# A change to a kernel

A Trainium2 kernel in raw Bass. Each change is traced through the code before it is run; then its result is given, and at the end why.

## The inputs

From the reference program:

~~~python
D_MODEL = 1024
BATCH = 1
SEQ = 1024
DEPTH = 1
DEC_BATCH = 8
DEC_SEQ = 8
PAST_LEN = 8192
PAGE_SIZE = 128
H_A = 4
DK_A = D_MODEL // 16
DV_A = D_MODEL // 8
GATE_RANK = 16
GATE_NORM = 16.0
H_B = 4
DK_B = D_MODEL // 8
DV_B = D_MODEL // 8
D_FF = -(-8 * D_MODEL // (3 * 256)) * 256
CHUNK = 32
EPS = 1e-6
SPLIT_SIZES = (H_A * DK_A, H_A * DK_A, H_A * DV_A, H_A * DV_A, GATE_RANK,
               H_B * DK_B, H_B * DK_B, H_B * DV_B, H_B * DV_B)
D_IN = sum(SPLIT_SIZES)
kernel_name = "hymba_gla_hgrn2_step"
_drawn_inputs = setup_inputs
def setup_inputs(seed: int = 0) -> dict:
    key = jax.random.key(seed)
    ks = jax.random.split(key, 20)
    f32 = jnp.float32
    nrm = lambda k, shape, s: jax.random.normal(k, shape, f32) * s
    return {
        "x_prompt": nrm(ks[0], (BATCH, SEQ, D_MODEL), 1.0),
        "x_sample": nrm(ks[1], (DEC_BATCH, DEC_SEQ, D_MODEL), 1.0),
        "state_gla": nrm(ks[2], (DEPTH, DEC_BATCH, H_A, DK_A, DV_A), 2.0),
        "state_hgrn": nrm(ks[3], (DEPTH, DEC_BATCH, H_B, DK_B, DV_B), 0.5),
        "norm_mix": 1.0 + nrm(ks[4], (DEPTH, D_MODEL), 0.02),
        "w_in": nrm(ks[5], (DEPTH, D_MODEL, D_IN), D_MODEL ** -0.5),
        "w_a2": nrm(ks[6], (DEPTH, GATE_RANK, H_A * DK_A), GATE_RANK ** -0.5),
        "b_a": nrm(ks[7], (DEPTH, H_A * DK_A), 0.01),
        "lb_param": nrm(ks[8], (DEPTH + 1, H_B * DK_B), 1.0),
        "onorm_a": 1.0 + nrm(ks[9], (DEPTH, DV_A), 0.02),
        "onorm_b": 1.0 + nrm(ks[10], (DEPTH, DV_B), 0.02),
        "w_o": nrm(ks[11], (DEPTH, D_MODEL, D_MODEL), D_MODEL ** -0.5),
        "norm_ffn": 1.0 + nrm(ks[12], (DEPTH, D_MODEL), 0.02),
        "w1": nrm(ks[13], (DEPTH, D_MODEL, D_FF), D_MODEL ** -0.5),
        "w3": nrm(ks[14], (DEPTH, D_MODEL, D_FF), D_MODEL ** -0.5),
        "w2": nrm(ks[15], (DEPTH, D_FF, D_MODEL), D_FF ** -0.5),
        "norm_final": 1.0 + nrm(ks[16], (D_MODEL,), 0.02),
    }
def setup_inputs(seed=0):
    import zlib
    import numpy as np
    out = dict(_drawn_inputs(seed))
    spreads = {}
    factors = {'b_a': 8.0, 'onorm_a': 6.138, 'onorm_b': 6.118, 'norm_ffn': 4.385, 'norm_final': 2.863}
    for name, (base, spread) in spreads.items():
        noise = np.random.default_rng([zlib.crc32(name.encode()), seed]).standard_normal(out[name].shape)
        drawn = base * np.exp(spread * noise) if base else spread * noise
        out[name] = __import__('jax').numpy.asarray(drawn.astype(out[name].dtype))
    for name, factor in factors.items():
        out[name] = (out[name] * factor).astype(out[name].dtype)
    return out
~~~

## The kernel

This version passes the check below. Parts that the changes do not touch are left out, as marked.

~~~python
from contextlib import ExitStack
import concourse.bass as bass
from concourse import mybir
F32 = mybir.dt.float32
F32R = mybir.dt.float32r
U32 = mybir.dt.uint32
ACT = mybir.ActivationFunctionType
ALU = mybir.AluOpType
P = 128
D = 1024
KT_D = D // P
SEQ = 1024
HALF = 512
SB, ST = 8, 8
NS = SB * ST
NTOK = SEQ + NS
HA, KA = 4, 64
HB = 4
NH = HA + HB
NH_0 = NH - 2
V = 128
RANK = 16
RANK2 = 2 * RANK
SLOTS = HA // 2 + HB
DFF = 2816
GROUPS = DFF // 256
CH = 32
SC = 128
# ... lines 29 to 34 left out
L_SIZE = KT_D * RANK2
# ... lines 36 to 38 left out
HALF_UNITS = O0_UNIT + O_UNITS
F0_UNIT = 2 * HALF_UNITS
A_TILES = 2 * (A_UNITS + G_UNITS)
QT, KTL, GT = 0, SLOTS, 2 * SLOTS
FT = KTL + HA // 2
# ... lines 44 to 50 left out
V_GMIX, V_GFFN, V_BA, V_LB, V_ONA, V_ONB, V_ALL = 0, 8, 16, 18, 26, 27, 28
PLACE = [4, 5, 6, 7, 0, 1, 2, 3, 8]
FF_CHUNKS = [(0, 384), (384, 384), (768, 320)]
# ... lines 54 to 61 stand in the diff
S_ORDER = [4, 5, 2, 3, 0, 1]
S_PLACES = [[0, 2, 1, 3], [4, 5, 6, 7]]
G_COLS = [[(0, 256), (256, 256 + NS)], [(0, HALF)]]
G_PIECES = [[(2, 4, 2, 2), (0, 3, 2, 4), (0, 3, 2, 4), (0, 3, 1, 0)],
# ... lines 66 to 68 left out
def g_pieces(h, c, at):
    done = sum(sum(G_PIECES[h][m]) for m in range(c)) + sum(G_PIECES[h][c][:at])
    return range(done, done + G_PIECES[h][c][at])
def g_piece(h, n):
    part = n % 2
    q = n // 2 % len(G_COLS[h])
    g, ft = divmod(n // 2 // len(G_COLS[h]), 2)
# ... lines 76 to 81 left out
def o_place(h, r, t):
    if t == 4:
        return (0, 1)[r % 2], 0
    banks = [(4, 5), (1, 6), (5, 2), (1, 0)][r] if h == 0 else [(4, 5), (6, 7)][r % 2]
# ... lines 86 to 92 left out
def build(nc, x_prompt, x_sample, state_gla, state_hgrn, wstream_a, wstream_l, wstream_b, wstream_f,
          consts, pvec, w_a2, norm_final,
          y_prompt, y_sample, new_gla_p, new_hgrn_p, new_gla_s, new_hgrn_s):
    with ExitStack() as ctx:
        def sem(name):
            return ctx.enter_context(nc.semaphore(name))
        def tensor(scope, name, shape, dt=F32):
# ... lines 100 to 108 stand in the diff
        ms = small[:, 0:9]
        ms2 = small[:, 87:88]
# ... lines 111 to 120 left out
        p_main = tensor(mix, "p_main", [P, NSC, A_TILES, SC])
# ... lines 122 to 124 left out
        val = tensor(mix, "val", [P, 5, NH * V])
# ... lines 126 to 130 left out
        h_hi = tensor(hscope, "h_hi", [P, KT_D, HALF + NS], F32R)
        h_lo = tensor(hscope, "h_lo", [P, KT_D, HALF + NS], F32R)
# ... lines 133 to 143 left out
        xscope = ExitStack()
        tensor(xscope, "p_main_place", [P, NSC * A_TILES * SC + 2 * NH * NS])
# ... lines 146 to 163 stand in the diff
        lr_t = [x_res[0:RANK2, 6, 0:HALF + NS], val[0:RANK2, 4, 0:HALF]]
        az_s = x_res[:, 7, 0:2 * NS].rearrange("p (a t) -> p a t", a=2)
        az_m = att[:].rearrange("p g n t -> p (g n t)").rearrange("p (c a t) -> p c a t", c=NSC, a=2)
        s_state = x_res[:, 0:SLOTS, :].rearrange("p s (b v) -> p s b v", b=SB)
# ... lines 168 to 176 left out
        k_place = [p_main[:, c, KTL + 2:KTL + 6, :] for c in range(NSC)]
# ... lines 178 to 183 stand in the diff
        m32 = con[:, C_M32:C_M32 + SLOTS * SC]
        m8 = p_samp[:, GT:GT + SLOTS, :].rearrange("p a t -> p (a t)")
        smask = con[0:NS, C_SMASK:C_SMASK + NS].bitcast(U32)
        bmask = con[0:NS, C_BMASK:C_BMASK + SB]
# ... lines 188 to 197 left out
        half_done = sem("weights_hi_first_half")
# ... lines 199 to 205 stand in the diff
        lb_e, lb_v = sem("lb_exp"), sem("lb_vector")
        eps_set = sem("eps_set")
        sq_done, lnms_done = sem("squares_done"), sem("ln_mean_done")
        rs_done, xn_done = sem("rstd_done"), sem("xn_done")
        tr_done, th_done, tl_done = sem("transposed"), sem("turned_hi"), sem("turned_lo")
        hi_done, lo_done, used = sem("weights_hi"), sem("weights_lo"), sem("unit_used")
# ... lines 212 to 242 left out
        ms_dve = sem("last_squares_added")
        oe_dve = sem("output_pairs_added")
# ... lines 245 to 250 stand in the diff
        block = ctx.enter_context(nc.Block())
# ... lines 252 to 254 left out
        def _(sp):
            def load_pair(p):
                for t in (2 * p, 2 * p + 1):
                    sp.dma_start(x_res[:, PLACE[t], :], x_prompt[t * P:(t + 1) * P, :]).then_inc(
                        x_ld[p] if t else x0_ld, 16)
            load_pair(0)
            sp.dma_start(con[:, 0:C_M32], consts[:, 0:C_M32]).then_inc(id_ld, 16)
            sp.dma_start(raw0[:], wstream_a[0]).then_inc(raw0_ld, 16)
            sp.dma_start(pv[:], pvec).then_inc(pv_ld, 16)
            load_pair(1)
            sp.dma_start(x_res[0:NS, 8, :], x_sample).then_inc(x_ld[2], 16)
# ... lines 266 to 351 left out
                    load_o(u0, 3)
# ... lines 353 to 366 stand in the diff
                    sp.dma_start(y_sample, x_res[0:NS, 8, :]).then_inc(out_st, 16)
                elif n < 8:
                    sp.dma_start(y_prompt[t * P:(t + 1) * P, :], x_res[:, PLACE[t], :]).then_inc(out_st, 16)
                else:
                    for q in range(2):
                        sp.wait_ge(yf_done, n + 1 + q)
                        cols = slice(512 * q, 512 * (q + 1))
                        sp.dma_start(y_prompt[t * P:(t + 1) * P, cols], x_res[:, PLACE[t], cols]).then_inc(out_st, 16)
            sp.wait_ge(out_st, 2 * 16 * NH + 16 * 10)
        def act_copies_before(u):
            h, r = divmod(u, HALF_UNITS)
            return G0_UNIT * h + min(r, G0_UNIT)
        def slot_of(u):
            return u % 2 if u < F0_UNIT else (u - F0_UNIT) % 3
# ... lines 381 to 386 stand in the diff
            nc.gpsimd.memset(fac[:], 1.0).then_inc(ones_fac, 1)
            nc.gpsimd.memset(state[:], 0.0).then_inc(zero_state, 1)
            for h in range(2):
                pool.wait_ge(lo_done, HALF_UNITS * h + L_UNIT + 1)
                s = slot_of(HALF_UNITS * h + L_UNIT)
                hi, lo = (w[s][:, 0:L_SIZE].rearrange("p (k n) -> p k n", k=KT_D)[:, :, RANK:RANK2]
                          for w in (whi, wlo))
                nc.gpsimd.tensor_copy(hi, lo).then_inc(paired, 1)
                pool.wait_ge(ev_v, HALF_UNITS * h + L_UNIT + 3)
                pool.wait_ge(ev_a, 2 + act_copies_before(HALF_UNITS * h + L_UNIT))
                parts = [p_main[:, :, 0:2, :]] + ([p_samp[:, 0:2, :]] if h == 0 else [])
# ... lines 398 to 450 left out
                if h == 0:
                    pool.wait_ge(s_on, 1)
# ... lines 453 to 478 stand in the diff
            main, samp = stage_parts(n)[:2]
            first = main[0][0]
# ... lines 481 to 484 left out
        def first_tiles(group):
            main, samp = stage_parts(0)[:2]
            return (main + [samp])[2 * group:2 * group + 2]
        def sum_place(C, g, samp=False):
# ... lines 489 to 495 left out
        def turns_in(h, r):
            return [k for part in turns_at(h, r) for k in (part if r >= 2 else [part])]
        def s_tiles(g, first=0):
# ... lines 499 to 504 stand in the diff
        def _(act):
            act.preload_act_table_set("natural_log_exp_and_others")
            def split_hi(u):
# ... lines 508 to 510 left out
                else:
                    act.wait_ge(raw0_ld, 16 * max(u, 1))
                if u >= 2:
                    act.wait_ge(used, u - 1)
                s = slot_of(u)
                first = 0
                if u in IN_HALVES:
                    first = 1024
                    nc.scalar.activation(whi[s][:, 0:first], raw_of(u)[:, 0:first], ACT.Copy).then_inc(half_done, 1)
# ... lines 520 to 588 left out
            def fold(scratch):
                nc.scalar.activation(scratch, x_res[NS:P, 8, :], ACT.Copy).then_inc(fold_act, 1)
# ... lines 591 to 662 left out
            for h in range(2):
# ... lines 664 to 827 left out
                if h == 0:
# ... lines 829 to 841 left out
                    nc.scalar.activation(pr_att[:, :, 0, :], s_gate, ACT.Copy).then_inc(oh_act, 1)
                else:
                    squares(2)
                    for r in range(O_UNITS):
                        if r:
                            split_hi(u0 + O0_UNIT + r + 1)
                        for k in turns_in(1, r):
# ... lines 849 to 870 stand in the diff
            squares(3)
# ... lines 872 to 907 stand in the diff
        @block.vector
        def _(dve):
            def split_lo(u):
# ... lines 911 to 913 left out
                if u in IN_HALVES:
                    first = 1024
                    dve.wait_ge(half_done, IN_HALVES.index(u) + 1)
                    nc.vector.tensor_tensor(wlo[s][:, 0:first], raw_of(u)[:, 0:first],
                                            whi[s][:, 0:first].bitcast(F32), ALU.subtract)
                dve.wait_ge(hi_done, u + 1)
                nc.vector.tensor_tensor(wlo[s][:, first:size], raw_of(u)[:, first:size],
                                        whi[s][:, first:size].bitcast(F32), ALU.subtract).then_inc(lo_done, 1)
# ... lines 922 to 957 left out
            def fold(count, scratch):
                dve.wait_ge(fold_act, count)
                nc.vector.tensor_tensor(x_res[0:NS, 8, :], x_res[0:NS, 8, :], scratch, ALU.add).then_inc(fold_dve, 1)
# ... lines 961 to 1077 left out
            for h in range(2):
# ... lines 1079 to 1293 left out
                if h == 0:
# ... lines 1295 to 1331 left out
                    nc.vector.tensor_tensor(pr_att[:, :, 1, :], s_gate, pr_att[:, :, 0, :].bitcast(F32),
                                            ALU.subtract).then_inc(ol_dve, 1)
                else:
                    for r in range(O_UNITS):
# ... lines 1336 to 1342 left out
                        dve.wait_ge(used, u + 1)
# ... lines 1344 to 1346 left out
            def lo_of(slot, raw, count):
# ... lines 1348 to 1374 stand in the diff
                dve.wait_ge(rsf, n + 1)
                for a, b in ([(0, D)] if n < 8 else [(0, 512), (512, D)]):
# ... lines 1377 to 1410 stand in the diff
            scale(3)
            scale(3, 1)
# ... lines 1413 to 1426 stand in the diff
                nc.tensor.matmul(out, a_hi, b_hi, start=first, stop=False)
                nc.tensor.matmul(out, a_hi, b_lo, start=False, stop=False)
                return nc.tensor.matmul(out, a_lo, b_hi, start=False, stop=last)
            def both(out, a, b_hi, b_lo, first, last):
                nc.tensor.matmul(out, a, b_hi, start=first, stop=False)
                return nc.tensor.matmul(out, a, b_lo, start=False, stop=last)
            def first_turn(p, kk):
                pe.wait_ge(xn_done, 2 * p + 2)
# ... lines 1435 to 1464 left out
            for h in range(2):
# ... lines 1466 to 1845 left out
                else:
# ... lines 1847 to 1857 left out
                    for r in range(2, O_UNITS):
                        o_tile(r, 4)
                        for t in range(4):
                            o_tile(r, t)
                            for k in turns_at(1, r)[t]:
# ... lines 1863 to 1877 stand in the diff
                a, b = slice(ft * P, (ft + 1) * P), slice(col, col + w)
                for k in range(first, end):
                    last = three(ps[:, 2 * (st % 2) + 1, 0:w], w3_hi[:, k, a], w3_lo[:, k, a],
                                 f_hi[:, k, b], f_lo[:, k, b], k == 0, k == KT_D - 1)
                if end == KT_D:
# ... lines 1883 to 1910 stand in the diff
            w1_step(0)
            w1_step(1)
            pe.wait_ge(lo_done, F0_UNIT + 2)
            pe.wait_ge(ev_v, F0_UNIT + 2)
# ... lines 1915 to 1918 left out
            for k in range(4, KT_D + 1):
# ... lines 1920 to 1934 stand in the diff
    w_in = f["w_in"][0]
# ... lines 1936 to 1940 left out
    def unit(w, rows, first, cols):
        part = w[:, first:first + cols]
# ... lines 1943 to 1953 left out
    wstream_f = np.stack([part for i in range(GROUPS) for part in (
        unit(w1, D, 256 * i, 256), unit(w3, D, 256 * i, 256), unit(w2[256 * i:256 * (i + 1)], 256, 0, D))])
# ... lines 1956 to 1994 left out
~~~

## The check

Each version is built for the chip and then run in the instruction-level simulator with its race detector on. The run must end, and the outputs must be finite and agree with the reference within bounds. A version can fail by a data race, a semaphore race, a deadlock, NaN or inf, wrong values, a read of memory that it has not written, or a refusal by the build. The simulator fills memory that was never written with NaN and refuses most reads of bytes that still belong to an earlier tile.

## Change 1, to the kernel above

~~~diff
--- before.py
+++ after.py
@@ -54,8 +54,16 @@
 def half_tiles(h):
     tiles = [(PLACE[4 * h + j], P, j * P) for j in range(4)]
     return tiles + [(8, NS, HALF)] if h == 0 else tiles
-OUT_TILES = [0, 1, 2, 3, 4, 5, 8, 6, 7]
-FINAL_TILES = [0, 1, 2, 3, 4, 5, 6, 8, 7]
+FINAL_TILES = [3, 0, 4, 1, 5, 2, 8, 7, 6]
+PAIRS = [(0, 3), (1, 4), (2, 5), (6, 7)]
+A11, A12, S3, A22, S1, S2, S4 = range(7)
+B11, B21, B22, T1, T2, T3, T4 = range(7)
+A21 = S1
+PRODUCTS = [(A11, B11), (S1, T1), (S3, T3), (S2, T2), (A12, B21), (A22, T4), (S4, B22)]
+ADDED = [(0, 0, 0), (1, 1, 0), (2, 0, 1), (4, 0, 0), (5, 1, 0), (6, 0, 1)]
+PAIR_PE, PAIR_DVE, PAIR_ACT = 7, 6, 4
+Y_PE, Y_DVE, Y_ACT = 4 * PAIR_PE + 2, 4 * PAIR_DVE + 2, 4 * PAIR_ACT
+MAIN, REST = slice(0, 384), slice(384, 512)
 ORDER = [0, 2, 4, 5, 1, 3, 6, 7]
 A_PLACES = [(g, at, ORDER[4 * g + at]) for at in (0, 1) for g in (0, 1)]
 B_PLACES = [(g, at, ORDER[4 * g + at]) for g in (0, 1) for at in (2, 3)]
@@ -100,9 +108,13 @@
             return scope.enter_context(nc.sbuf_tensor(name, shape, dt))
         con = tensor(ctx, "con", [P, C_ALL])
         pv = tensor(ctx, "pv", [P, V_ALL])
+        with ExitStack() as later:
+            g_sum = tensor(later, "g_sum", [P, 2, NS], F32R)
         wa2 = tensor(ctx, "wa2", [RANK2, HA * KA])
         x_res = tensor(ctx, "x_res", [P, 9, D])
         raw0 = tensor(ctx, "raw0", [P, 2048])
+        with ExitStack() as scratch:
+            w_all = tensor(scratch, "w_all", [P, 2048])
         whi = [tensor(ctx, f"whi{s}", [P, 2048], F32R) for s in range(2)]
         wlo = [tensor(ctx, f"wlo{s}", [P, 2048], F32R) for s in range(2)]
         small = tensor(ctx, "small", [P, 88])
@@ -146,18 +158,20 @@
         f_xn = tensor(xscope, "f_xn", [P, 3, D])
         xscope.close()
         ffn = ExitStack()
-        raw1 = tensor(ffn, "raw1", [P, 2048])
         yscope = ExitStack()
+        raw1 = tensor(yscope, "raw1", [P, 2048])
         f_xn3 = tensor(yscope, "f_xn3", [P, 4, D])
         yscope.close()
-        whi.append(tensor(ffn, "whi2", [P, 2048], F32R))
-        wlo.append(tensor(ffn, "wlo2", [P, 2048], F32R))
-        gated = tensor(ffn, "gated", [P, 2, 384])
-        nf = tensor(ffn, "nf", [P, D])
-        g_hi = tensor(ffn, "g_hi", [P, 2, SEQ], F32R)
-        g_lo = tensor(ffn, "g_lo", [P, 2, SEQ], F32R)
+        w2_hi = tensor(ffn, "w2_hi", [P, 7, 512], F32R)
+        with ExitStack() as sums:
+            w2_all = tensor(sums, "w2_all", [P, 7, 512])
+        w2_lo = tensor(ffn, "w2_lo", [P, 7, 512], F32R)
+        g_hi = tensor(ffn, "g_hi", [P, 7, 512], F32R)
+        with ExitStack() as sums:
+            g_all = tensor(sums, "g_all", [P, 7, 512])
+        g_lo = tensor(ffn, "g_lo", [P, 7, 512], F32R)
         g_samp = tensor(ffn, "g_samp", [P, 2, 2, NS], F32R)
-        tensor(ffn, "f_gap", [P, 2384])
+        tensor(ffn, "f_gap", [P, 80])
         f_hi = tensor(ffn, "f_hi", [P, KT_D, NTOK], F32R)
         f_lo = tensor(ffn, "f_lo", [P, KT_D, NTOK], F32R)
         ffn.close()
@@ -178,6 +192,11 @@
         s_att = k_place[0].rearrange("p a t -> p (a t)").rearrange("p (n t) -> p n t", n=NH)
         ps = ctx.enter_context(nc.psum_tensor("ps", [P, 8, 512], F32))
         raw_one = p_main[:, NSC - 1].rearrange("p a t -> p (a t)")[:, 0:2048]
+        y_copy = con[:, 0:1024].rearrange("p (s t) -> p s t", s=2)
+        s_all = con[:, 1024:1024 + 3 * NS].rearrange("p (k t) -> p k t", k=3)
+        nf = raw0[:, 0:D]
+        y_junk = raw0[:, D:2 * D]
+        y_fold = w_all[0:NS, 0:D]
         ident = con[:, C_ID:C_ID + P]
         ones = con[:, C_ONE:C_ONE + P]
         causal = con[:, C_CAUSAL:C_CAUSAL + P].bitcast(U32)
@@ -199,7 +218,7 @@
         one_ld = sem("unit_1_loaded")
         paired = sem("low_rank_parts_paired")
         xr_ld = sem("x_reloaded")
-        raw0_ld, raw1_ld = sem("raw0_loaded"), sem("raw1_loaded")
+        raw0_ld = sem("raw0_loaded")
         st_ld = sem("sample_states_loaded")
         nf_ld = sem("norm_final_loaded")
         out_st = sem("outputs_stored")
@@ -245,6 +264,11 @@
         fold_act, fold_dve = sem("sample_upper_copied"), sem("sample_folded")
         step_pe, silu_f, gm_done, gh_done, gl_done = (
             sem("ffn_step_done"), sem("ffn_silu"), sem("ffn_gated"), sem("ffn_g_hi"), sem("ffn_g_lo"))
+        gc_done, gsh_done, gs_done = sem("ffn_g_sums"), sem("ffn_sample_hi"), sem("ffn_sample_lo")
+        w1_used, t_done = sem("ffn_w1_used"), sem("ffn_w2_sums")
+        gss_done = sem("ffn_sample_sum")
+        xt_done, y_act, y_pool = sem("residuals_changed"), sem("ffn_out_copied"), sem("ffn_out_c22")
+        post_pool, post_dve = sem("outputs_changed_back"), sem("last_outputs_changed_back")
         y_pe, y_dve = sem("ffn_out_done"), sem("ffn_out_added")
         sqf, lnf, rsf, yf_done = (
             sem("final_squares"), sem("final_ln_mean"), sem("final_rstd"), sem("final_y"))
@@ -353,14 +377,13 @@
             for part in range(3):
                 sp.wait_ge(lo_done, F0_UNIT + part)
                 sp.dma_start(raw0[:], wstream_f[part]).then_inc(raw0_ld, 16)
-            sp.wait_ge(used, F0_UNIT)
-            sp.dma_start(nf[:], norm_final.partition_broadcast(P)).then_inc(nf_ld, 16)
             with sp.Fori(1, GROUPS) as i:
-                sp.wait_ge(lo_done, i * 3 + F0_UNIT)
-                sp.dma_start(raw0[:], wstream_f[bass.ds(i * 3, 1)].rearrange("u p c -> p (u c)")).then_inc(raw0_ld, 16)
-                sp.dma_start(raw1[:], wstream_f[bass.ds(i * 3 + 1, 1)].rearrange("u p c -> p (u c)")).then_inc(raw1_ld, 16)
-                sp.wait_ge(lo_done, i * 3 + F0_UNIT + 1)
-                sp.dma_start(raw0[:], wstream_f[bass.ds(i * 3 + 2, 1)].rearrange("u p c -> p (u c)")).then_inc(raw0_ld, 16)
+                for part in range(3):
+                    sp.wait_ge(lo_done, i * 3 + (F0_UNIT + part))
+                    sp.dma_start(raw0[:], wstream_f[bass.ds(i * 3 + part, 1)].rearrange("u p c -> p (u c)")
+                                 ).then_inc(raw0_ld, 16)
+            sp.wait_ge(lo_done, GROUPS * 3 + F0_UNIT)
+            sp.dma_start(nf, norm_final.partition_broadcast(P)).then_inc(nf_ld, 16)
             for n, t in enumerate(FINAL_TILES):
                 sp.wait_ge(yf_done, n + 1)
                 if t == 8:
@@ -381,6 +404,26 @@
         IN_HALVES = [0, V0_UNIT, HALF_UNITS + V0_UNIT]
         def raw_of(u):
             return raw_one if u == 1 else raw0
+        def wide(ap):
+            return ap.rearrange("p (a d) -> p a d", a=2)
+        def stage_parts(n):
+            hole = p_main[:, 0:2, KTL + 2:KTL + 6, :].rearrange("p c a t -> p c (a t)")
+            first = PLACE[4 * (n % 2)]
+            scratch = {0: [wide(val[:, j, :]) for j in range(4)],
+                       1: [wide(val[:, j, :]) for j in range(4)],
+                       2: [wide(f_xn[:, j, :]) for j in range(3)] + [hole],
+                       3: [wide(f_xn3[:, j, :]) for j in range(4)]}[n]
+            main = [(first + j, P, scratch[j] if n == 1 else wide(x_res[:, first + j, :]), scratch[j])
+                    for j in range(4)]
+            s_scratch = {0: wide(val[0:NS, 4, :]), 3: wide(raw1[0:NS, 0:D])}.get(n)
+            samp = (8, NS, wide(x_res[0:NS, 8, :]), s_scratch) if s_scratch is not None else None
+            hi, lo = (h_hi, h_lo) if n < 2 else (f_hi, f_lo)
+            return main, samp, hi, lo, HALF if n == 3 else 0, HALF if n == 0 else SEQ, V_GMIX if n < 2 else V_GFFN
+        N_STAGES = 4
+        def turn_bank(n, k):
+            return [1, (6, 4)[k % 2], (2, 3)[k % 2], 4 + k % 4][n]
+        def tiles_before(n):
+            return sum(len(stage_parts(m)[0]) + bool(stage_parts(m)[1]) for m in range(n))
         @block.gpsimd
         def _(pool):
             nc.gpsimd.memset(eps_t, EPS).then_inc(eps_set, 1)
@@ -453,26 +496,37 @@
                     pool.wait_ge(sg_dve, 1)
                     nc.gpsimd.tensor_tensor(s_gate, p_samp[:, 0:NH, :],
                                             p_samp[:, GT:GT + NH, :], ALU.mult).then_inc(s_og, 1)
-        def wide(ap):
-            return ap.rearrange("p (a d) -> p a d", a=2)
-        def stage_parts(n):
-            hole = p_main[:, 0:2, KTL + 2:KTL + 6, :].rearrange("p c a t -> p c (a t)")
-            first = PLACE[4 * (n % 2)]
-            scratch = {0: [wide(val[:, j, :]) for j in range(4)],
-                       1: [wide(val[:, j, :]) for j in range(4)],
-                       2: [wide(f_xn[:, j, :]) for j in range(3)] + [hole],
-                       3: [wide(f_xn3[:, j, :]) for j in range(4)]}[n]
-            main = [(first + j, P, scratch[j] if n == 1 else wide(x_res[:, first + j, :]), scratch[j])
-                    for j in range(4)]
-            s_scratch = {0: wide(val[0:NS, 4, :]), 3: wide(raw1[0:NS, 0:D])}.get(n)
-            samp = (8, NS, wide(x_res[0:NS, 8, :]), s_scratch) if s_scratch is not None else None
-            hi, lo = (h_hi, h_lo) if n < 2 else (f_hi, f_lo)
-            return main, samp, hi, lo, HALF if n == 3 else 0, HALF if n == 0 else SEQ, V_GMIX if n < 2 else V_GFFN
-        N_STAGES = 4
-        def turn_bank(n, k):
-            return [1, (6, 4)[k % 2], (2, 3)[k % 2], 4 + k % 4][n]
-        def tiles_before(n):
-            return sum(len(stage_parts(m)[0]) + bool(stage_parts(m)[1]) for m in range(n))
+            pairs = [[x_res[:, PLACE[t], :] for t in pair] for pair in PAIRS]
+            pool.wait_ge(xn_done, tiles_before(N_STAGES))
+            for x1, x2 in pairs:
+                nc.gpsimd.tensor_tensor(x2[:, 0:512], x2[:, 512:D], x2[:, 0:512], ALU.subtract).then_inc(xt_done, 1)
+                nc.gpsimd.tensor_tensor(x1[:, 512:D], x2[:, 512:D], x1[:, 512:D], ALU.subtract).then_inc(xt_done, 1)
+            def add_copies(i, p, at, first=False):
+                x = pairs[p][1][:, 512:D]
+                for m in range(4):
+                    pool.wait_ge(y_act, i * Y_ACT + (at + m + 1))
+                    if not (first and m == 0):
+                        pool.wait_ge(y_pool, i * Y_ACT + (at + m))
+                    nc.gpsimd.tensor_tensor(x, y_copy[:, m % 2, :], x, ALU.add).then_inc(y_pool, 1)
+            def change_back(p):
+                x1, x2 = pairs[p]
+                end = GROUPS - 1
+                pool.wait_ge(y_pool, end * Y_ACT + (p + 1) * PAIR_ACT)
+                for m, x in enumerate((x2[:, 0:512], x1[:, 512:D])):
+                    pool.wait_ge(y_dve, end * Y_DVE + p * PAIR_DVE + 5 + m)
+                    nc.gpsimd.tensor_tensor(x, x2[:, 512:D], x, ALU.subtract).then_inc(post_pool, 1)
+            def group(i, last=False, first=False):
+                if not first:
+                    add_copies(i, 3, 3 * PAIR_ACT - Y_ACT)
+                for p in range(3):
+                    add_copies(i, p, p * PAIR_ACT, first and p == 0)
+                    if last:
+                        change_back(p)
+            group(0, first=True)
+            with pool.Fori(1, GROUPS - 1) as i:
+                group(i)
+            group(GROUPS - 1, last=True)
+            add_copies(GROUPS - 1, 3, 3 * PAIR_ACT)
         def turns_before(n):
             return sum(KT_D * bool(stage_parts(m)[0]) + bool(stage_parts(m)[1]) for m in range(n))
         def row_groups(n):
@@ -499,6 +553,9 @@
             return p_samp[:, first:first + NH, :].rearrange("p (a b) t -> p a b t", b=4)[:, :, 2 * g:2 * g + 2, :]
         def by_two(ap):
             return ap.rearrange("p (a b) t -> p a b t", a=2)
+        def bank_of(pe_at, j):
+            pair_at = pe_at % Y_PE - (2 if pe_at == 3 * PAIR_PE + 2 else 0)
+            return 4 + (pair_at + j) % 4
         def split_count(C):
             return C + 1 if C < NSC else C + 2
         @block.scalar
@@ -849,22 +906,62 @@
                             turned_hi(2, k)
             def silu(i, st):
                 act.wait_ge(step_pe, i * 6 + (st + 1))
-                act.wait_ge(gl_done, i * 6 + (st + 1))
-                w = FF_CHUNKS[st // 2][1]
-                nc.scalar.activation(gated[:, st % 2, 0:w], ps[:, 2 * (st % 2), 0:w], ACT.Silu).then_inc(silu_f, 1)
+                b, s = (A11, A12, A21, A22, slice(A11, A21 + 1, A21 - A11), slice(A12, A22 + 1, A22 - A12))[st], st % 2
+                if st < 4:
+                    nc.scalar.activation(g_all[:, b, MAIN], ps[:, 2 * s, MAIN], ACT.Silu).then_inc(silu_f, 1)
+                else:
+                    nc.scalar.activation(g_all[:, b, REST], ps[:, 2 * s, 0:256].rearrange("p (b t) -> p b t", b=2), ACT.Silu)
+                    nc.scalar.activation(s_all[:, s, :], ps[:, 2 * s, 256:256 + NS], ACT.Silu).then_inc(silu_f, 1)
+            def copies(i, act_at, pe_at, first=False, products=range(4)):
+                for j in products:
+                    act.wait_ge(y_pe, i * Y_PE + (pe_at + j + 1))
+                    if not (first and j < 2):
+                        act.wait_ge(y_pool, i * Y_ACT + (act_at + j - 1))
+                    nc.scalar.activation(y_copy[:, j % 2, :], ps[:, bank_of(pe_at, j), :], ACT.Copy).then_inc(y_act, 1)
+            def blocks_hi(i, st):
+                if st < 2:
+                    act.wait_ge(gm_done, i * 6 + (st + 3))
+                else:
+                    act.wait_ge(gc_done, i * 8 + {2: 1, 3: 4, 5: 8}[st])
+                first, end, cols = {0: (A11, A12, MAIN), 1: (A12, S3, MAIN), 2: (S3, A22, MAIN),
+                                    3: (A22, 7, MAIN), 5: (0, 7, REST)}[st]
+                nc.scalar.activation(g_hi[:, first:end, cols], g_all[:, first:end, cols], ACT.Copy).then_inc(gh_done, 1)
             def split_w2(i):
-                act.wait_ge(raw0_ld, i * 32 + 16 * (F0_UNIT + 2))
-                nc.scalar.activation(whi[2][:], raw0[:], ACT.Copy).then_inc(hi_done, 1)
-            def split_next(i):
-                act.wait_ge(raw0_ld, i * 32 + 16 * (F0_UNIT + 3))
+                act.wait_ge(raw0_ld, i * 48 + 16 * (F0_UNIT + 2))
+                act.wait_ge(t_done, i * 4 + 4)
+                nc.scalar.activation(w2_hi[:, B11, :], raw0[:, 0:512], ACT.Copy)
+                nc.scalar.activation(w2_hi[:, B21:T1, :].rearrange("p b n -> p (b n)"), raw0[:, 1024:2048], ACT.Copy)
+                nc.scalar.activation(w2_hi[:, T1:7, :], w2_all[:, T1:7, :], ACT.Copy).then_inc(hi_done, 1)
+            def split_w1(i):
+                act.wait_ge(raw0_ld, i * 48 + 16 * (F0_UNIT + 3))
+                act.wait_ge(w1_used, i + 1)
                 nc.scalar.activation(whi[0][:], raw0[:], ACT.Copy).then_inc(hi_done, 1)
-                act.wait_ge(raw1_ld, i * 16 + 16)
-                nc.scalar.activation(whi[1][:], raw1[:], ACT.Copy).then_inc(hi_done, 1)
-            def ffn_group(i):
-                for st in range(6):
-                    silu(i, st)
+            def split_w3(i):
+                act.wait_ge(raw0_ld, i * 48 + 16 * (F0_UNIT + 4))
+                act.wait_ge(step_pe, i * 6 + 6)
+                nc.scalar.activation(whi[1][:], raw0[:], ACT.Copy).then_inc(hi_done, 1)
+            def ffn_group(i, first=False, last=False):
+                for st in range(5):
+                    if st or not first:
+                        silu(i, st)
+                    if st < 4:
+                        blocks_hi(i, st)
                     if st == 1:
+                        if not first:
+                            copies(i, 3 * PAIR_ACT - Y_ACT, 3 * PAIR_PE - Y_PE)
                         split_w2(i)
+                copies(i, 0, 0, first)
+                if not last:
+                    split_w1(i)
+                    silu(i, 5)
+                    for p in (1, 2):
+                        copies(i, p * PAIR_ACT, p * PAIR_PE)
+                    split_w3(i)
+                    blocks_hi(i, 5)
+                else:
+                    copies(i, PAIR_ACT, PAIR_PE)
+                    silu(i, 5)
+                    blocks_hi(i, 5)
             act.wait_ge(raw0_ld, 16 * (F0_UNIT + 1))
             act.wait_ge(used, F0_UNIT)
             nc.scalar.activation(whi[1][:], raw0[:], ACT.Copy).then_inc(hi_done, 1)
@@ -872,36 +969,38 @@
             silu(0, 0)
             for k in range(KT_D + 1):
                 turned_hi(3, k)
-            split_w2(0)
-            for st in range(1, 6):
-                silu(0, st)
-            split_next(0)
+            ffn_group(0, first=True)
             with act.Fori(1, GROUPS - 1) as i:
                 ffn_group(i)
-                split_next(i)
-            ffn_group(GROUPS - 1)
+            ffn_group(GROUPS - 1, last=True)
             act.preload_act_table_set("natural_log_exp_and_others")
+            end = GROUPS - 1
             for n, t in enumerate(FINAL_TILES):
                 rows = P if t < 8 else NS
-                at = OUT_TILES.index(t)
-                if n == 6:
-                    act.wait_ge(y_dve, (GROUPS - 1) * 18 + 2 * (OUT_TILES.index(8) + 1) + 4)
-                    fold(raw1[0:NS, D:2 * D])
-                if n < 8:
-                    act.wait_ge(y_dve, (GROUPS - 1) * 18 + 2 * (at + 1) + 4)
-                if t == 8:
+                if n < 4:
+                    copies(end, 2 * PAIR_ACT, 2 * PAIR_PE, products=[n])
+                elif n < 6:
+                    copies(end, 3 * PAIR_ACT, 3 * PAIR_PE + 2, products=[2 * n - 8, 2 * n - 7])
+                if n < 6:
+                    act.wait_ge(post_pool, n + 1)
+                elif t == 8:
+                    act.wait_ge(y_dve, end * Y_DVE + 3 * PAIR_DVE + 2)
+                    fold(y_fold)
                     act.wait_ge(fold_dve, 2)
+                elif n == 7:
+                    act.wait_ge(post_dve, 1)
                 if n:
                     act.wait_ge(sqf, n)
                 if n < 8:
-                    nc.scalar.activation(raw1[0:rows, 0:D], x_res[0:rows, PLACE[t], :], ACT.Square,
+                    nc.scalar.activation(y_junk[0:rows], x_res[0:rows, PLACE[t], :], ACT.Square,
                                          accum_out=ms[0:rows, t:t + 1]).then_inc(sqf, 1)
                     act.wait_ge(sqf, n + 1)
                 else:
                     for q, stat in enumerate((ms[:, t:t + 1], ms2)):
-                        act.wait_ge(y_dve, (GROUPS - 1) * 18 + 2 * at + q + 5)
-                        nc.scalar.activation(raw1[:, 512 * q:512 * (q + 1)],
-                                             x_res[:, PLACE[t], 512 * q:512 * (q + 1)], ACT.Square,
+                        if q:
+                            act.wait_ge(post_dve, 2)
+                        cols = slice(512 * q, 512 * (q + 1))
+                        nc.scalar.activation(y_junk[:, cols], x_res[:, PLACE[t], cols], ACT.Square,
                                              accum_out=stat).then_inc(sqf, 1)
                     act.wait_ge(ms_dve, 1)
                 inverse_root(ms[0:rows, t:t + 1], rs[0:rows, t:t + 1], lnf, n + 1, rsf)
@@ -1348,27 +1447,85 @@
                 dve.wait_ge(hi_done, count)
                 nc.vector.tensor_tensor(wlo[slot][:], raw[:], whi[slot][:].bitcast(F32),
                                         ALU.subtract).then_inc(lo_done, 1)
-            dve.sem_inc(gl_done, 2)
-            dve.sem_inc(y_dve, 4)
+            dve.sem_inc(gm_done, 2)
+            def add(out, a, b, op, done):
+                nc.vector.tensor_tensor(out, a, b, op).then_inc(done, 1)
+            def blocks_lo(i, first, end, cols, hi):
+                dve.wait_ge(gh_done, i * 5 + hi)
+                nc.vector.tensor_tensor(g_lo[:, first:end, cols], g_all[:, first:end, cols],
+                                        g_hi[:, first:end, cols].bitcast(F32), ALU.subtract).then_inc(gl_done, 1)
+            def sums_of(i, cols, count):
+                g = [g_all[:, b, cols] for b in range(7)]
+                add(g[S1], g[A21], g[A22], ALU.add, gc_done)
+                dve.wait_ge(gc_done, i * 8 + (count + 1))
+                add(g[S2], g[S1], g[A11], ALU.subtract, gc_done)
+                dve.wait_ge(gc_done, i * 8 + (count + 2))
+                add(g[S4], g[S2], g[A12], ALU.subtract, gc_done)
+                dve.wait_ge(gc_done, i * 8 + (count + 3))
             def gate_step(i, st):
-                ch, ft = divmod(st, 2)
-                col, w = FF_CHUNKS[ch]
                 n, s = i * 6 + (st + 1), st % 2
                 dve.wait_ge(silu_f, n)
-                nc.vector.tensor_tensor(gated[:, s, 0:w], gated[:, s, 0:w], ps[:, 2 * s + 1, 0:w],
-                                        ALU.mult).then_inc(gm_done, 1)
-                dve.wait_ge(gm_done, n)
-                main = min(w, SEQ - col)
-                parts = [(gated[:, s, 0:main], g_hi[:, ft, col:col + main], g_lo[:, ft, col:col + main])]
-                if main < w:
-                    parts.append((gated[:, s, main:w], g_samp[:, ft, 0], g_samp[:, ft, 1]))
-                for g, hi, lo in parts:
-                    last = nc.vector.tensor_copy(hi, g)
-                last.then_inc(gh_done, 1)
-                dve.wait_ge(gh_done, n)
-                for g, hi, lo in parts:
-                    last = nc.vector.tensor_tensor(lo, g, hi.bitcast(F32), ALU.subtract)
-                last.then_inc(gl_done, 1)
+                b = (A11, A12, A21, A22, slice(A11, A21 + 1, A21 - A11), slice(A12, A22 + 1, A22 - A12))[st]
+                if st < 4:
+                    x = g_all[:, b, MAIN]
+                    nc.vector.tensor_tensor(x, x, ps[:, 2 * s + 1, MAIN], ALU.mult).then_inc(gm_done, 1)
+                else:
+                    x = g_all[:, b, REST]
+                    nc.vector.tensor_tensor(x, x, ps[:, 2 * s + 1, 0:256].rearrange("p (b t) -> p b t", b=2), ALU.mult)
+                    x = s_all[:, s, :]
+                    nc.vector.tensor_tensor(x, x, ps[:, 2 * s + 1, 256:256 + NS], ALU.mult).then_inc(gm_done, 1)
+                if st >= 2:
+                    dve.wait_ge(gm_done, i * 6 + (st + 3))
+                if st == 2 or st == 4:
+                    cols = MAIN if st == 2 else REST
+                    add(g_all[:, S3, cols], g_all[:, A21, cols], g_all[:, A11, cols], ALU.subtract, gc_done)
+                if st == 3:
+                    sums_of(i, MAIN, 1)
+                    blocks_lo(i, A11, A22, MAIN, 3)
+                    blocks_lo(i, A22, 7, MAIN, 4)
+                if st == 5:
+                    add(s_all[:, 2, :], s_all[:, 0, :], s_all[:, 1, :], ALU.add, gss_done)
+                    sums_of(i, REST, 5)
+                    dve.wait_ge(gss_done, i + 1)
+                    nc.vector.tensor_copy(g_samp[:, :, 0], s_all[:, 0:2, :])
+                    nc.vector.tensor_copy(g_sum[:, 0], s_all[:, 2, :]).then_inc(gsh_done, 1)
+                    blocks_lo(i, 0, 7, REST, 5)
+                    dve.wait_ge(gsh_done, i + 1)
+                    nc.vector.tensor_tensor(g_samp[:, :, 1], s_all[:, 0:2, :], g_samp[:, :, 0].bitcast(F32), ALU.subtract)
+                    nc.vector.tensor_tensor(g_sum[:, 1], s_all[:, 2, :], g_sum[:, 0].bitcast(F32),
+                                            ALU.subtract).then_inc(gs_done, 1)
+            def w2_sums(i):
+                b11, b12, b21, b22 = (raw0[:, 512 * j:512 * (j + 1)] for j in range(4))
+                dve.wait_ge(raw0_ld, i * 48 + 16 * (F0_UNIT + 2))
+                add(w2_all[:, T1, :], b12, b11, ALU.subtract, t_done)
+                add(w2_all[:, T3, :], b12, b22, ALU.subtract, t_done)
+                dve.wait_ge(t_done, i * 4 + 1)
+                add(w2_all[:, T2, :], b22, w2_all[:, T1, :], ALU.subtract, t_done)
+                dve.wait_ge(t_done, i * 4 + 3)
+                add(w2_all[:, T4, :], w2_all[:, T2, :], b21, ALU.subtract, t_done)
+            def w2_lows(i):
+                dve.wait_ge(hi_done, i * 3 + (F0_UNIT + 3))
+                hi = w2_hi[:].bitcast(F32)
+                nc.vector.tensor_tensor(w2_lo[:, B11, :], raw0[:, 0:512], hi[:, B11, :], ALU.subtract)
+                nc.vector.tensor_tensor(w2_lo[:, B21:T1, :], raw0[:, 1024:2048].rearrange("p (b n) -> p b n", b=2),
+                                        hi[:, B21:T1, :], ALU.subtract)
+                nc.vector.tensor_tensor(w2_lo[:, T1:7, :], w2_all[:, T1:7, :], hi[:, T1:7, :],
+                                        ALU.subtract).then_inc(lo_done, 1)
+            def add_pair(i, p, pe_at, dve_at, act_at):
+                tiles = [x_res[:, PLACE[t], :] for t in PAIRS[p]]
+                for m, (j, e, q) in enumerate(ADDED):
+                    if m < 3:
+                        dve.wait_ge(y_act, i * Y_ACT + (act_at + j + 1))
+                    else:
+                        dve.wait_ge(y_pe, i * Y_PE + (pe_at + j + 1))
+                        dve.wait_ge(y_dve, i * Y_DVE + (dve_at + m - 2))
+                    x = tiles[e][:, 512 * q:512 * (q + 1)]
+                    nc.vector.tensor_tensor(x, ps[:, bank_of(pe_at, j), :], x, ALU.add).then_inc(y_dve, 1)
+            def add_sample(i, pe_at, banks):
+                for q in range(2):
+                    dve.wait_ge(y_pe, i * Y_PE + (pe_at + q + 1))
+                    x = x_res[:, 8, 512 * q:512 * (q + 1)]
+                    nc.vector.tensor_tensor(x, ps[:, banks[q], :], x, ALU.add).then_inc(y_dve, 1)
             def final_norm(n):
                 t = FINAL_TILES[n]
                 rows = P if t < 8 else NS
@@ -1377,34 +1534,22 @@
                     x = x_res[0:rows, PLACE[t], a:b]
                     nc.vector.scalar_tensor_tensor(out=x, in0=x, scalar=rs[0:rows, t:t + 1], in1=nf[0:rows, a:b],
                                                    op0=ALU.mult, op1=ALU.mult).then_inc(yf_done, 1)
-            def add_outputs(i, last_group):
-                for n, t in enumerate(OUT_TILES):
-                    for q in range(2):
-                        m = 2 * n + q
-                        dve.wait_ge(y_pe, i * 18 + (m + 1))
-                        x = x_res[:, PLACE[t], 512 * q:512 * (q + 1)]
-                        nc.vector.tensor_tensor(x, ps[:, 4 + m % 4, :], x, ALU.add).then_inc(y_dve, 1)
-                        if last_group and n == 8 and q == 0:
-                            final_norm(6)
-                    if not last_group and n == 2:
-                        lo_of(0, raw0, i * 3 + (F0_UNIT + 4))
-                    if not last_group and n == 5:
-                        lo_of(1, raw1, i * 3 + (F0_UNIT + 5))
-                    if last_group and 1 <= n <= 6:
-                        final_norm(n - 1)
-                    if last_group and n == 7:
-                        fold(2, raw1[0:NS, D:2 * D])
-                    if last_group and n == 8:
-                        final_norm(7)
-                        dve.wait_ge(sqf, 10)
-                        nc.vector.tensor_tensor(ms[:, 7:8], ms[:, 7:8], ms2, ALU.add).then_inc(ms_dve, 1)
-                        final_norm(8)
-            def ffn_group(i, last_group):
-                for st in range(6):
-                    gate_step(i, st)
-                    if st == 1:
-                        lo_of(2, raw0, i * 3 + (F0_UNIT + 3))
-                add_outputs(i, last_group)
+            def add_rest(i):
+                add_pair(i, 3, 3 * PAIR_PE - Y_PE, 3 * PAIR_DVE - Y_DVE, 3 * PAIR_ACT - Y_ACT)
+                add_sample(i, 4 * PAIR_PE - Y_PE, (4, 5))
+            def second_part(i):
+                w2_sums(i)
+                gate_step(i, 2)
+                w2_lows(i)
+                gate_step(i, 3)
+                gate_step(i, 4)
+                add_pair(i, 0, 0, 0, 0)
+            def next_weights(i):
+                lo_of(0, raw0, i * 3 + (F0_UNIT + 4))
+                for p in (1, 2):
+                    add_pair(i, p, p * PAIR_PE, p * PAIR_DVE, p * PAIR_ACT)
+                lo_of(1, raw0, i * 3 + (F0_UNIT + 5))
+                gate_step(i, 5)
             lo_of(1, raw0, F0_UNIT + 2)
             fold(1, raw1[0:NS, D:2 * D])
             nc.vector.memset(x_res[NS:P, 8, :], 0.0)
@@ -1413,14 +1558,44 @@
             gate_step(0, 0)
             for k in range(KT_D + 1):
                 turned_lo(3, k)
-            lo_of(2, raw0, F0_UNIT + 3)
-            for st in range(1, 6):
-                gate_step(0, st)
-            add_outputs(0, False)
+            gate_step(0, 1)
+            dve.wait_ge(xt_done, 8)
+            second_part(0)
+            next_weights(0)
             with dve.Fori(1, GROUPS - 1) as i:
-                ffn_group(i, False)
+                gate_step(i, 0)
+                gate_step(i, 1)
+                add_rest(i)
+                second_part(i)
+                next_weights(i)
+            end = GROUPS - 1
+            gate_step(end, 0)
+            gate_step(end, 1)
+            add_rest(end)
+            second_part(end)
+            add_pair(end, 1, PAIR_PE, PAIR_DVE, PAIR_ACT)
+            gate_step(end, 5)
             dve.wait_ge(nf_ld, 16)
-            ffn_group(GROUPS - 1, True)
+            final_norm(0)
+            add_pair(end, 2, 2 * PAIR_PE, 2 * PAIR_DVE, 2 * PAIR_ACT)
+            final_norm(1)
+            add_sample(end, 3 * PAIR_PE, (0, 1))
+            final_norm(2)
+            add_pair(end, 3, 3 * PAIR_PE + 2, 3 * PAIR_DVE + 2, 3 * PAIR_ACT)
+            dve.wait_ge(y_pool, GROUPS * Y_ACT)
+            x1, x2 = (x_res[:, PLACE[t], :] for t in PAIRS[3])
+            for n, (x, q) in enumerate(((x2, 0), (x1, 1))):
+                x = x[:, 512 * q:512 * (q + 1)]
+                dve.wait_ge(y_dve, end * Y_DVE + 3 * PAIR_DVE + 2 + 5 + n)
+                nc.vector.tensor_tensor(x, x2[:, 512:1024], x, ALU.subtract).then_inc(post_dve, 1)
+            for n in (3, 4, 5):
+                final_norm(n)
+            fold(2, y_fold)
+            for n in (6, 7):
+                final_norm(n)
+            dve.wait_ge(sqf, 10)
+            nc.vector.tensor_tensor(ms[:, 6:7], ms[:, 6:7], ms2, ALU.add).then_inc(ms_dve, 1)
+            final_norm(8)
         @block.tensor
         def _(pe):
             def three(out, a_hi, a_lo, b_hi, b_lo, first, last):
@@ -1863,15 +2038,15 @@
                                 turn(2, k)
             w1_hi, w3_hi = (whi[s][:].rearrange("p (k n) -> p k n", k=KT_D) for s in range(2))
             w1_lo, w3_lo = (wlo[s][:].rearrange("p (k n) -> p k n", k=KT_D) for s in range(2))
-            w2_hi = whi[2][:].rearrange("p (k n) -> p k n", k=2)
-            w2_lo = wlo[2][:].rearrange("p (k n) -> p k n", k=2)
             def w1_step(st):
                 ch, ft = divmod(st, 2)
                 col, w = FF_CHUNKS[ch]
                 a, b = slice(ft * P, (ft + 1) * P), slice(col, col + w)
                 for k in range(KT_D):
-                    three(ps[:, 2 * (st % 2), 0:w], w1_hi[:, k, a], w1_lo[:, k, a], f_hi[:, k, b], f_lo[:, k, b],
-                          k == 0, k == KT_D - 1)
+                    last = three(ps[:, 2 * (st % 2), 0:w], w1_hi[:, k, a], w1_lo[:, k, a],
+                                 f_hi[:, k, b], f_lo[:, k, b], k == 0, k == KT_D - 1)
+                if st == 5:
+                    last.then_inc(w1_used, 1)
             def w3_step(st, first=0, end=KT_D):
                 ch, ft = divmod(st, 2)
                 col, w = FF_CHUNKS[ch]
@@ -1883,28 +2058,54 @@
                     last.then_inc(step_pe, 1)
             def hidden(i, steps):
                 for st in steps:
-                    pe.wait_ge(gl_done, i * 6 + (st + 1))
+                    pe.wait_ge(gm_done, i * 6 + (st + 1))
+                    if st == 0:
+                        pe.wait_ge(lo_done, i * 3 + (F0_UNIT + 1))
                     w1_step(st)
+                    if st == 0:
+                        pe.wait_ge(lo_done, i * 3 + (F0_UNIT + 2))
                     w3_step(st)
-            def outputs(i):
+            def pair(i, p, pe_at, dve_at, act_at, ahead=None, first=False):
+                a = slice(p * P, (p + 1) * P)
+                def read(by_dve, by_act, dve_from, act_from):
+                    if by_dve:
+                        pe.wait_ge(y_dve, i * Y_DVE + (dve_from + by_dve))
+                    if by_act:
+                        pe.wait_ge(y_act, i * Y_ACT + (act_from + by_act))
+                for j, (s, t) in enumerate(PRODUCTS):
+                    if j >= 4:
+                        read(j - 3, 0, dve_at, act_at)
+                    elif ahead:
+                        read(*((0, 4), (4, 0), (5, 0), (6, 0))[j], *ahead)
+                    elif j == 0 and not first:
+                        pe.wait_ge(y_dve, i * Y_DVE)
+                        pe.wait_ge(y_act, i * Y_ACT)
+                    three(ps[:, bank_of(pe_at, j), :], g_hi[:, s, a], g_lo[:, s, a], w2_hi[:, t, :], w2_lo[:, t, :],
+                          True, True).then_inc(y_pe, 1)
+            def sample_outputs(i, banks, ahead):
+                x = [v.rearrange("p e t -> p (e t)") for v in (g_samp[:, 0], g_samp[:, 1], g_sum[:])]
+                def product(q, k, t, start):
+                    return both(ps[:, banks[q], :], x[k], w2_hi[:, t, :], w2_lo[:, t, :], start, not start)
+                if ahead:
+                    pe.wait_ge(y_act, i * Y_ACT + (ahead[1] + 4))
+                product(0, 0, B11, True)
+                product(0, 1, B21, False).then_inc(y_pe, 1)
+                if ahead:
+                    pe.wait_ge(y_dve, i * Y_DVE + (ahead[0] + 4))
+                product(1, 2, B22, True)
+                product(1, 0, T3, False).then_inc(y_pe, 1)
+            def rest(i):
+                at = (3 * PAIR_DVE - Y_DVE, 3 * PAIR_ACT - Y_ACT)
+                pe.wait_ge(gl_done, i * 3)
+                pair(i, 3, 3 * PAIR_PE - Y_PE, *at, ahead=(2 * PAIR_DVE - Y_DVE, 2 * PAIR_ACT - Y_ACT))
+                pe.wait_ge(gs_done, i)
+                sample_outputs(i, (4, 5), at)
+            def first_pair(i, first=False):
                 pe.wait_ge(lo_done, i * 3 + (F0_UNIT + 3))
-                for n, t in enumerate(OUT_TILES):
-                    if n % 3 == 0:
-                        pe.wait_ge(gl_done, i * 6 + (2 * (n // 3) + 4))
-                    for q in range(2):
-                        m = 2 * n + q
-                        pe.wait_ge(y_dve, i * 18 + (m + 1))
-                        o = ps[:, 4 + m % 4, :]
-                        for k in range(2):
-                            b = slice(512 * q, 512 * (q + 1))
-                            if t < 8:
-                                a = slice(t * P, (t + 1) * P)
-                                last = three(o, g_hi[:, k, a], g_lo[:, k, a], w2_hi[:, k, b], w2_lo[:, k, b],
-                                             k == 0, k == 1)
-                            else:
-                                last = both(o, g_samp[:, k].rearrange("p e t -> p (e t)"), w2_hi[:, k, b], w2_lo[:, k, b],
-                                            k == 0, k == 1)
-                        last.then_inc(y_pe, 1)
+                pe.wait_ge(gl_done, i * 3 + 2)
+                pair(i, 0, 0, 0, 0, first=first)
+            def next_pair(i, p):
+                pair(i, p, p * PAIR_PE, p * PAIR_DVE, p * PAIR_ACT, ahead=((p - 1) * PAIR_DVE, (p - 1) * PAIR_ACT))
             pe.wait_ge(lo_done, F0_UNIT + 1)
             pe.wait_ge(ev_v, F0_UNIT + 1)
             pe.wait_ge(tl_done, turns_before(3))
@@ -1920,15 +2121,32 @@
                 turn(3, k)
             w3_step(1, 3)
             pe.wait_ge(tl_done, turns_before(N_STAGES))
-            hidden(0, range(2, 6))
-            outputs(0)
+            hidden(0, range(2, 5))
+            first_pair(0, True)
+            hidden(0, [5])
+            next_pair(0, 1)
+            next_pair(0, 2)
             with pe.Fori(1, GROUPS - 1) as i:
-                pe.wait_ge(lo_done, i * 3 + (F0_UNIT + 2))
-                hidden(i, range(6))
-                outputs(i)
-            pe.wait_ge(lo_done, (GROUPS - 1) * 3 + (F0_UNIT + 2))
-            hidden(GROUPS - 1, range(6))
-            outputs(GROUPS - 1)
+                hidden(i, range(2))
+                rest(i)
+                hidden(i, range(2, 5))
+                first_pair(i)
+                hidden(i, [5])
+                next_pair(i, 1)
+                next_pair(i, 2)
+            end = GROUPS - 1
+            hidden(end, range(2))
+            rest(end)
+            hidden(end, range(2, 5))
+            first_pair(end)
+            next_pair(end, 1)
+            hidden(end, [5])
+            next_pair(end, 2)
+            pe.wait_ge(gm_done, end * 6 + 8)
+            pe.wait_ge(gs_done, end + 1)
+            sample_outputs(end, (0, 1), None)
+            pe.wait_ge(gl_done, end * 3 + 3)
+            pair(end, 3, 3 * PAIR_PE + 2, 3 * PAIR_DVE + 2, 3 * PAIR_ACT, ahead=(2 * PAIR_DVE, 2 * PAIR_ACT))
 def _layout(inputs):
     import numpy as np
     f = {k: np.asarray(v) for k, v in inputs.items()}
~~~

### Trace

**Step 1. Inventory.**
- Constants: `PAIRS`, a new `FINAL_TILES` order, block indices, `PRODUCTS`, `ADDED`, and counts per group Y_PE 30, Y_DVE 26, Y_ACT 16.
- Aliases: `g_sum` over `wa2`, `w_all` over `whi[0]`. The ffn scope gets `w2_hi`, `w2_all`/`w2_lo`, `g_hi`, `g_all`/`g_lo`, and a smaller `f_gap`. `raw1` moves to `yscope`.
- Views: `y_copy` and `s_all` in `con`; `nf` and `y_junk` in `raw0`.
- Semaphores: `raw1_ld` goes; `gc_done`, `t_done`, `xt_done`, `y_act`, `y_pool`, `post_*` and others arrive.
- SP: all FFN weights pass through `raw0`.
- Pool: changes the residuals, adds copies, changes back.
- ACT, DVE, PE: new FFN groups and a new tail.

**Step 2. Is the algebra right?** S3 = A21-A11 and T3 = B12-B22 are both negated, so their product keeps its sign. S4 = S2-A12 is negated alone. T1 = B12-B11, T2 = B22-T1, T4 = T2-B21. Pool sums j0..j3 into x2's right half, which is C22. x2's left half starts as x22-x21 and gains j1+j5; x22 minus it gives C21. x1's right half starts as x22-x12 and gains j2+j6, giving C12. C11 gains j0+j4. For the sample, (A1+A2)B22 + A1(B12-B22) = A1B12 + A2B22. All agree.

**Step 3. Are tokens and blocks matched?** Chunk 0 holds tokens 0..383 (tiles 0,1,2), chunk 1 tiles 3,4,5, chunk 2 tiles 6,7 and the sample. `slice(A11, A21 + 1, A21 - A11)` is slice(0,5,4), blocks 0 and 4; the other is slice(1,4,2), blocks 1 and 3. Both have two entries, against PSUM shaped (2,128). `raw0` quarters are B11, B12, B21, B22, as `w2_sums` uses them.

**Step 4. Space and overlays.** Old ffn words before `f_hi`: 2048+4096+768+1024+4096+256+2384 = 14672. New: 4·3584+256+80 = 14672, so `f_hi` stays put. `raw1` and `f_xn3` keep offsets 0..6143, now under `w2_hi` and `w2_all`. The first write there is `w2_sums(0)`, after every `turned_lo(3, k)`, so the transposes have read them. `silu(0, 0)` writes `g_all` from word 10752. It waits for `step_pe`, and PE first waits `tl_done, turns_before(3)`. `g_sum` uses 128 words of `wa2`'s 256, long after the gates. C_ALL and the mix layout are left out.

**Step 5. In-place blocks.** `g_lo` shares bytes with `g_all`. The MAIN sums run before `blocks_lo`, so A11, A12 and A22 are still whole. `blocks_hi(2)` waits gc 8i+1 (S3), `blocks_hi(3)` 8i+4, and REST 8i+8. DVE makes S3 fifth and the other REST sums sixth to eighth. gh counts five per group and gl three; the waits 5i+3, 5i+4, 5i+5, 3i+2 and 3i fit. T sums count T1, T3, T2, T4; waits 4i+1, 4i+3 and 4i+4 fit.

Can group i's writes hit operands still being read? `silu(i, 0)` waits for step 6i+1, which PE issues after the previous pairs 0..2. The Trainium skill's TensorE page says matmuls complete in program order. The REST blocks are written from step 4 on, after `rest(i)`. `w2_sums(i)` follows `add_rest(i)`, whose last wait is for the second sample product.

**Step 6. Weights.** Unit 1 does not use `raw0_ld`, hence 16·u for unit u. Group 0's w2 waits 16(F0+2), the next w1 16(F0+3), the next w3 16(F0+4). At i=1 SP waits lo_done F0+3, F0+4, F0+5. `whi[0]` is guarded by `w1_used`, `whi[1]` by step 6i+6. PE at i=1 waits F0+4 before w1 and F0+5 before w3. The last count F0+33 releases `nf`, after every reader of `raw0`.

**Step 7. PSUM banks.** Pair 0 uses 4,5,6,7,4,5,6; pair 1 uses 7,4,5,6,7,4,5; pair 2 6,7,4,5,6,7,4; pair 3 5,6,7,4,5,6,7 (-9 mod 30 = 21, and 23-2 = 21). Next j0 reuses the old j3 bank and waits for four copies. Next j1, j2, j3 reuse j4, j5, j6 and wait for 4, 5, 6 adds. j4..j6 reuse j0..j2 after 1, 2, 3 adds. Can ACT and DVE read one bank together? For j0..j2 DVE waits for `y_act`; j3 is ACT's alone and j4..j6 DVE's alone. Sample banks 4 and 5 wait for copy 4 and add 4. At the end banks 0 and 1 wait for gm 6·end+8, every gate.

**Step 8. Copies.** Copy j waits `y_pool` ≥ act_at+j-1, exactly Pool's use of copy j-2 in that half. For j=0 of the next pair it is the old j2. Pool chains each add by `y_pool`. Its first add lacks that wait, but its `y_act` hangs on PE, on lo_done F0+3, and on DVE's `xt_done` 8. Pool's residual change waits xn_done 18, after all normalisation reads. The operands lie in SBUF, so Pool may use them.

**Step 9. Middle cycle.** ACT: silu 0,1, old pair 3 copies, w2, silu 2,3,4, copies 0, w1, silu 5, copies 1,2, w3, REST hi. DVE: gates 0,1, old adds, T sums, gate 2, w2 lows, gates 3,4, pair 0, w1 low, pairs 1,2, w3 low, gate 5. PE supplies steps 0,1, rest, 2..4, pair 0, step 5, pairs 1,2. w1's hi needs step 5's w1 part, whose own gate wait needs gate 3 only (gm 6i+6, with 2 preset) and which stands behind pair 0. REST hi needs gate 5's sums, and DVE needs REST hi only afterwards. No cycle appears.

**Step 10. Tail.** Does `final_norm(0)` overwrite tile 3's right half while Pool's second change-back still reads it? Of the change-back counts, rsf 1 needs only post_pool 1, which looks open. But DVE passed `add_pair(end, 1)`, needing copy j2 of pair 1, and that copy waited for y_pool 16·end+5. That is a Pool add issued after `change_back(0)`. The GPSIMD queue is FIFO per core, and completion joins all eight cores. Closed. For tile 4, the n=2 copy waits y_pool offset 9, after `change_back(1)`. For tile 5, the n=4 copies reach only offset 12, before `change_back(2)`; yet DVE waits `y_pool, GROUPS * Y_ACT` before `final_norm(3)`. Closed too.

Deadlock here? DVE's pair 2 needs copies made at ACT n=0..2, and none needs `yf_done`. Pair 3's copies at n=4,5 need post_pool 4 and 5, adds through pair 2 (at n=5 also Pool's first two adds of pair 3), and PE's pair 3. Tile 8 waits y_dve offset 20, which `add_sample` makes. Tiles 7 and 6 wait post_dve 1 and 2. Tile 6 is ninth, `ms[:, 6:7]` matches, sqf reaches 10, and SP stores ten pieces.

**Step 11. Weighing.** No printed line gives a fault. The riskiest access is `final_norm(0)` over tile 3, closed by `act.wait_ge(y_pool, ...)` in `copies` for pair 1. Remaining doubt: unseen layout lines and the detector's view of in-order Pool completion. The forecast is a pass.

Verdict before the run: it passes the check (chance of passing: 83 in 100).

### Result

The version passed the check. It also gave the right result on a Trainium2 chip.

## Why change 1 passed

A near version failed with a data race:

~~~text
PsumBankConflict: PSUM bank conflict (core 0): DVE READ(ps) and the earlier Activation READ(ps) both use PSUM bank 4, partitions 0-31, and nothing orders them: the earlier instruction is Activation instruction #390 and engine DVE is only synchronized with Activation instructions through #389.
Prior Instruction I-1469 : ACT Activation wait:S[ffn_out_done]>=1 out=[dt.float32@con_set:[[1224, 128], [1, 512]]] in=[dt.float32@ps_set+2048:[[4096, 128], [1, 512]], 0, 1, 0] func=ActivationFunctionType.Copy  update:S[ffn_out_copied]++1
[cut]
~~~

From that version to this one (the hunks that bear on the fault; one other is left out):

~~~diff
--- before.py
+++ after.py
@@ -1512,9 +1512,11 @@
                 nc.vector.tensor_tensor(w2_lo[:, T1:7, :], w2_all[:, T1:7, :], hi[:, T1:7, :],
                                         ALU.subtract).then_inc(lo_done, 1)
-            def add_pair(i, p, pe_at, dve_at):
+            def add_pair(i, p, pe_at, dve_at, act_at):
                 tiles = [x_res[:, PLACE[t], :] for t in PAIRS[p]]
                 for m, (j, e, q) in enumerate(ADDED):
-                    dve.wait_ge(y_pe, i * Y_PE + (pe_at + j + 1))
-                    if m >= 3:
+                    if m < 3:
+                        dve.wait_ge(y_act, i * Y_ACT + (act_at + j + 1))
+                    else:
+                        dve.wait_ge(y_pe, i * Y_PE + (pe_at + j + 1))
                         dve.wait_ge(y_dve, i * Y_DVE + (dve_at + m - 2))
                     x = tiles[e][:, 512 * q:512 * (q + 1)]
@@ -1534,5 +1536,5 @@
                                                    op0=ALU.mult, op1=ALU.mult).then_inc(yf_done, 1)
             def add_rest(i):
-                add_pair(i, 3, 3 * PAIR_PE - Y_PE, 3 * PAIR_DVE - Y_DVE)
+                add_pair(i, 3, 3 * PAIR_PE - Y_PE, 3 * PAIR_DVE - Y_DVE, 3 * PAIR_ACT - Y_ACT)
                 add_sample(i, 4 * PAIR_PE - Y_PE, (4, 5))
             def second_part(i):
@@ -1542,9 +1544,9 @@
                 gate_step(i, 3)
                 gate_step(i, 4)
-                add_pair(i, 0, 0, 0)
+                add_pair(i, 0, 0, 0, 0)
             def next_weights(i):
                 lo_of(0, raw0, i * 3 + (F0_UNIT + 4))
                 for p in (1, 2):
-                    add_pair(i, p, p * PAIR_PE, p * PAIR_DVE)
+                    add_pair(i, p, p * PAIR_PE, p * PAIR_DVE, p * PAIR_ACT)
                 lo_of(1, raw0, i * 3 + (F0_UNIT + 5))
                 gate_step(i, 5)
@@ -1572,13 +1574,13 @@
             add_rest(end)
             second_part(end)
-            add_pair(end, 1, PAIR_PE, PAIR_DVE)
+            add_pair(end, 1, PAIR_PE, PAIR_DVE, PAIR_ACT)
             gate_step(end, 5)
             dve.wait_ge(nf_ld, 16)
             final_norm(0)
-            add_pair(end, 2, 2 * PAIR_PE, 2 * PAIR_DVE)
+            add_pair(end, 2, 2 * PAIR_PE, 2 * PAIR_DVE, 2 * PAIR_ACT)
             final_norm(1)
             add_sample(end, 3 * PAIR_PE, (0, 1))
             final_norm(2)
-            add_pair(end, 3, 3 * PAIR_PE + 2, 3 * PAIR_DVE + 2)
+            add_pair(end, 3, 3 * PAIR_PE + 2, 3 * PAIR_DVE + 2, 3 * PAIR_ACT)
             dve.wait_ge(y_pool, GROUPS * Y_ACT)
             x1, x2 = (x_res[:, PLACE[t], :] for t in PAIRS[3])
@@ -2073,5 +2075,5 @@
                 for j, (s, t) in enumerate(PRODUCTS):
                     if j >= 4:
-                        read(j - 3, j - 3, dve_at, act_at)
+                        read(j - 3, 0, dve_at, act_at)
                     elif ahead:
                         read(*((0, 4), (4, 0), (5, 0), (6, 0))[j], *ahead)
~~~

The weak place is the PSUM bank that two engines read. For products 0 to 2 of a pair, ACT's `copies` and DVE's `add_pair` both read `ps[:, bank_of(pe_at, j), :]`. `y_pe` releases both at once. In this version DVE waits instead on `dve.wait_ge(y_act, i * Y_ACT + (act_at + j + 1))`, so its read starts after the copy of the same product.

The near version made DVE wait only on `y_pe`. Its message names bank 4, partitions 0-31, a DVE read and the earlier ACT instruction #390. The printed I-1469 waits for `S[ffn_out_done]>=1`, so it is the copy of product 0. DVE's instruction is cut from the message and is likely the first add of pair 0. Two reads do conflict: the Trainium skill's PSUM page says different engines must not access one bank and quadrant at once, reads against reads included, and that colliding readers mostly get wrong data.

Product 3 is ACT's alone and products 4 to 6 are DVE's alone. Since DVE's adds now follow the copies, PE can refill for products 4 to 6 on `read(j - 3, 0, dve_at, act_at)`: the `y_dve` count carries the copy with it.

The trace in hindsight. The forecast was right. Step 7 decided it: it asked whether ACT and DVE can read one bank together and closed that with DVE's wait for `y_act`. Recounted: 30, 26 and 16 increments per group, 14672 words before `f_hi` in both layouts, and `y_pool` offsets 5, 9 and 12 in the tail. Step 11 ranked `final_norm(0)` as riskiest; the near run shows the shared bank read was another place that breaks. Step 4 left C_ALL and the mix layout open; the near message gives `con` 1224 words per partition, and the views end at 1216. The pass settles the doubt about in-order Pool completion only for the checker, while the separate chip run gave the right result.

To carry over. When a change makes a second engine read a matmul result in PSUM, check that the two readers of each bank are ordered with each other, not merely each with the matmul. Then check that the count on which the bank is refilled covers both.
